# A change to a kernel

A Trainium2 kernel in Tile for eight cores. Each change is traced through the code before it is run; then its result is given, and at the end why.

## The inputs

From the reference program:

~~~python
D_MODEL = 1024
BATCH = 1
SEQ = 512
DEPTH = 2
GRID_W = 64
CTX_LEN = 256
EPS = 1e-6
GDN_HEADS = 8
GDN_DK = 64
GDN_DV = 64
GDN_KEY_W = GDN_HEADS * GDN_DK
GDN_VAL_W = GDN_HEADS * GDN_DV
CONV_W = 2 * GDN_KEY_W + GDN_VAL_W
CONV_K = 5
CHUNK = 64
MLA_HEADS = 8
QK_NOPE = 64
QK_ROPE = 32
V_DIM = 64
Q_LORA = 256
KV_LORA = 128
ROPE_THETA = 10000.0
AXIS_DIM = QK_ROPE // 2
Q_BLOCK = 128
MIX_WIDTH = GDN_VAL_W + MLA_HEADS * V_DIM
FFN_HIDDEN = -(-8 * D_MODEL // (3 * 256)) * 256
IN_SPLITS = (CONV_W, GDN_VAL_W, 2 * GDN_HEADS, 2 * GDN_HEADS, Q_LORA, KV_LORA, QK_ROPE)
IN_COLS = sum(IN_SPLITS)
kernel_name = 'hybrid_gdn_mla_dit_block'
_drawn_inputs = setup_float32
def setup_float32(seed: int = 0) -> dict:
    key = jax.random.key(0)
    ks = jax.random.split(key, 24)
    f32 = jnp.float32
    def nrm(k, shape, fan_in, scale=1.0):
        return jax.random.normal(k, shape, f32) * (scale * fan_in ** -0.5)
    def gain(k, shape):
        return 1.0 + 0.02 * jax.random.normal(k, shape, f32)
    dt = jnp.exp(jax.random.uniform(ks[9], (DEPTH, 2, GDN_HEADS), f32, math.log(1e-3), math.log(1e-1)))
    return {
        'x': jax.random.normal(ks[0], (BATCH, SEQ, D_MODEL), f32),
        'c': jax.random.normal(ks[1], (BATCH, D_MODEL), f32),
        'ctx': jax.random.normal(ks[2], (BATCH, CTX_LEN, D_MODEL), f32),
        'c_ctx': jax.random.normal(ks[3], (D_MODEL,), f32),
        'w_mod': nrm(ks[4], (DEPTH, D_MODEL, 6 * D_MODEL), D_MODEL, 0.5),
        'b_mod': 0.02 * jax.random.normal(ks[5], (DEPTH, 6 * D_MODEL), f32),
        'norm1_g': gain(ks[6], (DEPTH, D_MODEL)),
        'norm2_g': gain(ks[7], (DEPTH, D_MODEL)),
        'w_in': nrm(ks[8], (DEPTH, D_MODEL, IN_COLS), D_MODEL),
        'conv_w': nrm(ks[10], (DEPTH, CONV_K, CONV_W), CONV_K),
        'a_log': jnp.log(jax.random.uniform(ks[11], (DEPTH, 2, GDN_HEADS), f32, 1.0, 16.0)),
        'dt_bias': dt + jnp.log(-jnp.expm1(-dt)),
        'gdn_norm_g': gain(ks[12], (DEPTH, GDN_DV)),
        'q_norm_g': gain(ks[13], (DEPTH, Q_LORA)),
        'w_uq': nrm(ks[14], (DEPTH, Q_LORA, MLA_HEADS * (QK_NOPE + QK_ROPE)), Q_LORA),
        'kv_norm_g': gain(ks[15], (DEPTH, KV_LORA)),
        'w_ukv': nrm(ks[16], (DEPTH, KV_LORA, MLA_HEADS * (QK_NOPE + V_DIM)), KV_LORA),
        'w_out': nrm(ks[17], (DEPTH, MIX_WIDTH, D_MODEL), MIX_WIDTH),
        'w_gate': nrm(ks[18], (DEPTH, D_MODEL, FFN_HIDDEN), D_MODEL),
        'w_up': nrm(ks[19], (DEPTH, D_MODEL, FFN_HIDDEN), D_MODEL),
        'w_down': nrm(ks[20], (DEPTH, FFN_HIDDEN, D_MODEL), FFN_HIDDEN),
        'final_norm_g': gain(ks[21], (D_MODEL,)),
    }
def setup_float32(seed=0):
    import zlib
    import numpy as np
    out = dict(_drawn_inputs(seed))
    spreads = {}
    factors = {'norm1_g': 8.0,
     'norm2_g': 6.546,
     'gdn_norm_g': 8.0,
     'q_norm_g': 8.0,
     'kv_norm_g': 8.0,
     'final_norm_g': 2.742}
    for name, (base, spread) in spreads.items():
        noise = np.random.default_rng([zlib.crc32(name.encode()), seed]).standard_normal(out[name].shape)
        drawn = base * np.exp(spread * noise) if base else spread * noise
        out[name] = __import__('jax').numpy.asarray(drawn.astype(out[name].dtype))
    for name, factor in factors.items():
        out[name] = (out[name] * factor).astype(out[name].dtype)
    return out
def setup_inputs():
    return {k: jnp.asarray(v).astype(jnp.bfloat16) for k, v in setup_float32(0).items()}
~~~

## The kernel

This version passes the check below. Parts that the changes do not touch are left out, as marked.

~~~python
import math
import numpy as np
import concourse.bass as bass
import concourse.kernels.custom_comms.mesh as mesh
import concourse.tile as tile
from concourse import mybir
ACT = mybir.ActivationFunctionType
OP = mybir.AluOpType
AX = mybir.AxisListType
F32 = mybir.dt.float32
BF = mybir.dt.bfloat16
HF = mybir.dt.float16
RG = [list(range(8))]
EPS = 1e-6
NT = 768
C = 64
NCH = 12
# ... lines 18 to 28 left out
def _tables():
# ... lines 30 to 32 left out
    ident = np.eye(128)
# ... lines 34 to 53 left out
    cs = np.concatenate([np.cos(an).T, np.sin(an).T], axis=0)
# ... lines 55 to 59 left out
def kernel(tc: tile.TileContext, ins: dict, outs: list) -> None:
    nc = tc.nc
    V, S, G, T = nc.vector, nc.scalar, nc.gpsimd, nc.tensor
    out = outs[0]
    t_f32, t_bf, t_cs, t_own = _tables()
    def bc(ap, shape):
        return ap.to_broadcast(shape)
    SYNC = mybir.DependencyInfo(mybir.DependencyClass.Sync, mybir.DependencyReason.DATA)
    NOSYNC = mybir.DependencyInfo(mybir.DependencyClass.NoSync, mybir.DependencyReason.DATA)
    def after(inst, prev, info=SYNC):
        tc.add_manual_dep(inst.ins, prev.ins.name, info, reason="order")
# ... lines 71 to 78 left out
    def act(dst, src, fn, **kw):
        i = S.activation(dst, src, fn, **kw)
        if fn in (ACT.Exp, ACT.Ln, ACT.Silu):
            if table["load"] is not None:
                after(i, table["load"], NOSYNC)
            table["used"].append(i)
        return i
    SILU, EXPLN = "silu_and_others", "natural_log_exp_and_others"
    with tc.sbuf_pool(name="w", bufs=1) as wp, tc.sbuf_pool(name="a", bufs=1) as ap_, tc.psum_pool(name="ps", bufs=1) as pp:
        def sb(name, shape, dt=None, bufs=1, pool=None, tag=None):
            dt = dt or (BF if pool is not None else HF)
            return (pool or ap_).tile(shape, dt, name=name, tag=tag or name, bufs=bufs)
        def pg_(name):
            return pp.tile([128, 512], F32, name=name, tag="g", bufs=4)
        def pm2(name):
            return pp.tile([128, 1024], F32, name=name, tag="m2", bufs=1)
        def pm1(name):
            return pp.tile([128, 512], F32, name=name, tag="m1", bufs=2)
        pid_s = nc.sync.partition_id()
# ... lines 98 to 102 left out
        wmA, wmB = {}, {}
        def load_sec(l, sec, issue):
            if sec < 2:
                if sec == 0:
                    wmA[l] = sb(f"wmA{l}", [128, 2, 8, 128], pool=wp, tag="wmA")
                dst = wmA[l][:, sec]
            else:
# ... lines 110 to 116 stand in the diff
        load_sec(0, 1, plain)
        vb = sb("vb", [96, 128], pool=wp)
        V.memset(vb[:], 0.0)
        xin = sb("xin", [96, 1024], pool=wp)
# ... lines 121 to 148 stand in the diff
            d, wi = W[l], ins["w_in"][l]
            d["qk"] = sb(f"wqk{l}", [128, 8, 128], pool=wp)
            d["zv"] = sb(f"wzv{l}", [128, 8, 128], pool=wp)
            for nm, o0, base in (("qk", 0, 0), ("qk", 64, 512), ("zv", 64, 1024), ("zv", 0, 1536)):
                issue(d[nm][:, :, o0:o0 + 64], kp(wi[:, bass.ds(pid_s * 64 + base, 64)]))
        def load_shared(l, issue):
            d, wi = W[l], ins["w_in"][l]
            d["ab"] = sb(f"wab{l}", [128, 8, 32], pool=wp)
            issue(d["ab"][:], kp(wi[:, 2048:2080]))
            d["m"] = sb(f"wm{l}", [128, 8, 448], pool=wp)
            issue(d["m"][:, :, 0:416], kp(wi[:, 2080:2496]))
        def load_mla(l, issue):
            d = W[l]
            d["uq"] = sb(f"wuq{l}", [128, 2, 128], pool=wp)
            issue(d["uq"][:, :, 0:96], kp(ins["w_uq"][l]))
            d["ukv"] = sb(f"wukv{l}", [128, 128], pool=wp)
            issue(d["ukv"][:], ins["w_ukv"][l])
        def rot(l, nm, lo):
            src = W[l][nm][:, :, lo:lo + 32].rearrange("p k (a h e) -> p k a h e", a=2, h=2)
            dst = W[l][nm][:, :, lo + 32:lo + 64].rearrange("p k (a h e) -> p k a h e", a=2, h=2)
# ... lines 169 to 171 left out
        def rot_m(l):
            rot(l, "m", 384)
        def rot_u(l):
            rot(l, "uq", 64)
        def load_out(l, issue):
            d = W[l]
            d["o"] = sb(f"wo{l}", [128, 8, 1024], pool=wp, tag="wo")
            for hq in range(2):
                for hf in range(2):
                    issue(d["o"][64 * hf:64 * hf + 64, 4 * hq:4 * hq + 4],
                          ins["w_out"][l, 512 * hf + 256 * hq:512 * hf + 256 * hq + 256, :].rearrange("(h p) n -> p h n", p=64))
        def load_ffn(l, issue):
            d = W[l]
            for nm, src in (("g", "w_gate"), ("u", "w_up")):
                d[nm] = sb(f"w{nm}{l}", [128, 8, 352], pool=wp, tag=f"w{nm}")
                for hk in range(2):
                    issue(d[nm][:, 4 * hk:4 * hk + 4], kp(ins[src][l, 512 * hk:512 * hk + 512, :]))
            d["d"] = sb(f"wd{l}", [128, 3, 1024], pool=wp, tag="wd")
            issue(d["d"][:, 0:2, :], kp(ins["w_down"][l, 0:256, :]))
            issue(d["d"][0:96, 2, :], ins["w_down"][l, 256:352, :])
        onesr = sb("onesr", [128, 128], pool=wp)
# ... lines 193 to 206 left out
        ident, same_b, strict_b, i2_b = cb[:, 0:128], cb[:, 128:256], cb[:, 256:320], cb[:, 320:384]
        levm = [cb[:, 384 + 64 * q_:448 + 64 * q_] for q_ in range(6)]
# ... lines 209 to 216 left out
        vec = sb("vec", [128, 96], F32, pool=wp)
# ... lines 218 to 223 left out
        mods = [{}, {}]
        def mod_stage(l, wt, s0, ns):
            mps = pm1("mps")
            for j in range(ns):
# ... lines 228 to 234 stand in the diff
            for j in range(ns):
                sec = s0 + j
                mv = allm[:, :, 2 * j:2 * j + 2]
# ... lines 238 to 264 stand in the diff
            T.matmul(xv[:, k, 0:96], xin[:, 128 * k:128 * k + 128], ident[0:96, 0:96], start=True, stop=True)
        xT = sb("xT", [128, 8, 96], F32)
        V.tensor_copy(xT[:], xv[:, :, 0:96])
# ... lines 268 to 294 stand in the diff
                for (o0, n, t), v, sem in zip(pieces, views, cc.sems):
                    cc.remote_dma_broadcast_einops(v, h[:, :, o0:o0 + n], remote_sem=sem, repeat="R p k t -> S p k R t")
                for (o0, n, t), sem in zip(pieces, cc.sems):
                    cc.wait_inc(sem, 16, acquire=[t[:]])
# ... lines 299 to 302 left out
        v1 = sb("v1", [128, 6, 128])
        V.memset(v1[:, :, 0:64], 1.0)
        Sst = sb("Sst", [128, NCH, 64])
# ... lines 306 to 311 left out
        def conv_diag(l):
            a = sb(f"dqk{l}", [128, 5, 128], pool=wp)
            b = sb(f"dv{l}", [128, 5, 64], pool=wp)
            for t in range(5):
                V.tensor_scalar(a[:, t, :], ident, vec[:, 60 + 5 * l + t:61 + 5 * l + t], None, op0=OP.mult)
                V.tensor_scalar(b[64:128, t, :], i2_b[64:128, :], vec[64:128, 70 + 5 * l + t:71 + 5 * l + t], None, op0=OP.mult)
            dqk.append(a)
            dv.append(b)
# ... lines 320 to 342 stand in the diff
            ops = pm2("ops")
            ov = ops[:, 0:512].rearrange("p (j t) -> p j t", t=128)
            if l == 0:
                rot_m(0)
# ... lines 347 to 380 left out
            lall = sb("lall", [128, 4, NT])
            lvx = lall[:, :, 0:512].rearrange("p j (r t) -> p j r t", t=64)
            lvc = lall[:, :, 512:768].rearrange("p j (r t) -> p j r t", t=32)
            with tc.collective(replica_groups=RG, shared_outs=[gr[:], lall[:]], sems=2) as cc:
                s0, s1 = cc.sems
                cc.remote_dma_broadcast_einops(gr[:], gts[:], remote_sem=s0, rearrange="R p S j -> S p R j")
                cc.remote_dma_broadcast_einops(lvx, lat[:, :, 0:64], remote_sem=s1, repeat="R p j t -> S p j R t")
                cc.remote_dma_broadcast_einops(lvc, lat[:, :, 64:96], remote_sem=s1, repeat="R p j t -> S p j R t")
                cc.wait_inc(s0, 16, acquire=[gr[:]])
                cc.wait_inc(s1, 32, acquire=[lall[:]])
            kT = lall[:, 3, :]
            ckv = lall[:, 2, :]
# ... lines 393 to 397 left out
            for o0, n, p0, hal in seg:
# ... lines 399 to 410 left out
                act(qks[:, o0:o0 + n], qkc[:, 0:n], ACT.Silu)
                vc = pg_("vc")
                for t in range(5):
                    T.matmul(vc[64:128, 0:n], dv[l][64:128, t, :], prev[64:128, p0 - 2 + t:p0 - 2 + t + n], start=t == 0, stop=t == 4)
# ... lines 415 to 430 stand in the diff
                sl = slice(o0, o0 + n)
                qsq = sb("qsq", [128, 512], BF, bufs=2)
                V.tensor_tensor(qsq[:, 0:n], qks[:, sl], qks[:, sl], op=OP.mult)
                qss = pg_("qss")
# ... lines 435 to 440 left out
            GB = sb("GB", [128, 2, NCH], F32)
            gv = gr[:].rearrange("p r (k d) -> p k r d", d=2)
            for d in range(2):
                V.tensor_copy(GB[64 * d:64 * d + 64, :, 0:8], gv[0:64, :, :, d])
# ... lines 445 to 450 stand in the diff
            gc_ = sb("gc_", [128, 5, NCH], F32)
            V.tensor_copy(gc_[:, 0, :], sp[:, 0:12])
            V.tensor_copy(gc_[:, 1, :], sp[:, 16:28])
            V.tensor_tensor(gc_[:, 3, :], gc_[:, 1, :], gc_[:, 0, :], op=OP.subtract)
# ... lines 455 to 457 left out
            def col(ap2, g):
                a, b = GRP[g]
                return bc(ap2[:, a:b].unsqueeze(2), B6)
            def msk(m):
                return bc(m.unsqueeze(1), B6)
            def v6(t):
                return t[:, 0:384].rearrange("p (c i) -> p c i", i=64)
            def fl(t):
# ... lines 466 to 486 stand in the diff
                kb = QK[64:128, 0, cl].rearrange("p (c i) -> p c i", i=64)
                qb = QK[64:128, 1, cl].rearrange("p (c i) -> p c i", i=64)
                vb_ = vs[64:128, cl].rearrange("p (c i) -> p c i", i=64)
                gb = pg_("gb")
                T.matmul(gb[:, 0:384], same_f, fl(gm[g]), start=True, stop=True)
                ers[g] = sb(f"er{g}", [128, 384])
                act(ers[g][:], gb[:, 0:384], ACT.Exp)
                X = sb(f"X{g}", B6, F32, tag=f"gm{g}")
                V.tensor_tensor(X[:], v6(gb), gmp[g][:], op=OP.subtract)
# ... lines 496 to 502 stand in the diff
                V.tensor_tensor(Nm[g][:], v6(gp), EN[g][:], op=OP.mult)
                R_[g] = g6("Rm", g, bufs=2)
# ... lines 505 to 514 stand in the diff
                kb = QK[64:128, 0, cl].rearrange("p (c i) -> p c i", i=64)
                qb = QK[64:128, 1, cl].rearrange("p (c i) -> p c i", i=64)
                vb_ = vs[64:128, cl].rearrange("p (c i) -> p c i", i=64)
                ktp = pg_("ktp")
# ... lines 519 to 526 left out
                S.copy(vt[g][:], v6(vtp))
                kqp = pg_("kqp")
                halves(lambda c, s: T.matmul(v6(kqp)[s, c, :], kb[:, c, :], qb[:, c, :], start=True, stop=True))
                PT[g] = g6("PT", g)
# ... lines 531 to 556 stand in the diff
                U[g] = g6("U", g)
                V.tensor_tensor(U[g][:], v6(up), col(GB[:, 1, :], g), op=OP.mult)
                wpp = pg_("wpp")
                halves(lambda c, s: T.matmul(v6(wpp)[s, c, :], R_[g][s, c, :], ke[g][s, c, :], start=True, stop=True))
                Wt[g] = g6("Wt", g)
                V.tensor_tensor(Wt[g][:], v6(wpp), col(GB[:, 1, :], g), op=OP.mult)
                mp = pg_("mp")
# ... lines 564 to 572 stand in the diff
                    c, cn = order[n][d], order[n + 1][d]
                    s = slice(64 * d, 64 * d + 64)
                    st = pg_("st")
# ... lines 576 to 591 stand in the diff
                for c in range(n // 64):
                    oo = op_[0:64, 64 * c:64 * c + 64]
                    T.matmul(oo, ck(U, al, c0 + c), ck(PT, al, c0 + c), start=True, stop=False)
                    T.matmul(oo, Sst[:, c0 + c, :], ck(Qt, al, c0 + c), start=False, stop=True)
                osq = sb("osq", [64, 512], BF)
                S.activation(osq[:, 0:n], op_[0:64, 0:n], ACT.Square)
                oss = pg_("oss")
                T.matmul(oss[0:64, 0:n], ones64[:], osq[:, 0:n], start=True, stop=True)
                ors = sb("ors", [64, 512], F32)
                rsqrt(ors[:, 0:n], oss[0:64, 0:n], 64)
# ... lines 602 to 690 stand in the diff
            if not last:
                hallx2 = sb("hallx", [128, 8, 512])
# ... lines 693 to 695 left out
                hallx2 = sb("hallx", [128, 8, 256])
# ... lines 697 to 699 left out
            for (o0, n), (_, _, hal) in zip(place, pieces):
                for ht in range(3):
                    m = 128 if ht < 2 else 96
                    pg = pg_("pg")
                    pu = pg if n == 256 else pg_("pu")
                    u0 = 256 if n == 256 else 0
                    for k in range(8):
                        T.matmul(pg[0:m, 0:n], w["g"][:, k, 128 * ht:128 * ht + m], hal[:, k, :], start=k == 0, stop=k == 7)
# ... lines 708 to 722 stand in the diff
                    for q_, (o0, n) in enumerate(place):
                        pd = pg_("pd")
                        for ht in range(3):
                            m = 128 if ht < 2 else 96
                            T.matmul(pd[:, 0:n], w["d"][0:m, ht, 128 * dt:128 * dt + 128], hh[0:m, ht, o0:o0 + n], start=ht == 0, stop=ht == 2)
                        dst = tok(fo, j, o0, n)
                        src = pd[:, 0:n].rearrange("p (s t) -> p s t", s=8)
                        gcol = md["g2"][:, dt, (1 if o0 == 512 else 0):(2 if o0 == 512 else 1)]
# ... lines 731 to 734 left out
                mesh.tile_mesh_einops_device(tc, fr[:, :, :, 0:nt], fo[:, :, :, 0:nt], rearrange="R p S k t -> S p R k t", replica_groups=RG)
                sm = pm1("sm")
                smv = sm[:, 0:192].rearrange("p (k t) -> p k t", t=96)[:, :, 0:nt]
# ... lines 738 to 754 stand in the diff
~~~

## The check

Each version is built for the chip and then run in the instruction-level simulator with its race detector on. The run must end, and the outputs must be finite and agree with the reference within bounds. A version can fail by a data race, a semaphore race, a deadlock, NaN or inf, wrong values, a read of memory that it has not written, or a refusal by the build. The simulator fills memory that was never written with NaN and refuses most reads of bytes that still belong to an earlier tile. Tile gives a tile its slot at its first write; tiles of one tag take their slots in the order in which the code first writes them, while other ready work may be reordered; a deadlock over slots is found when the kernel is built. The race detector takes semaphore waits and drains, with what follows from them, as order. Queue order serves between TensorE's matmuls and transposes, except in the row-tile case below; on another engine it does not order a compute instruction's write after an earlier compute instruction's read, whatever the distance. It also counts as data races, when nothing orders them, two engines on one PSUM bank and 32-partition quadrant, reads included; two matmuls from different row tiles of one tiling mode into one bank and quadrant; and two Pool instructions in which different Q7 cores both read or both write the same 16 partitions, the cores being counted from each operand's start partition. A wait on an engine's compute instruction covers its earlier compute instructions. Most reads of SBUF or PSUM bytes last written under another tensor's name are refused, padding included.

## Change 1, to the kernel above

~~~diff
--- before.py
+++ after.py
@@ -110,7 +110,7 @@
                 if sec == 2:
                     wmB[l] = sb(f"wmB{l}", [128, 4, 8, 128], pool=wp, tag="wmB")
                 dst = wmB[l][:, sec - 2]
-            issue(dst, ins["w_mod"][l][:, bass.ds(pid_s * 128 + 1024 * sec, 128)].rearrange("(k p) c -> p k c", p=128))
+            return issue(dst, ins["w_mod"][l][:, bass.ds(pid_s * 128 + 1024 * sec, 128)].rearrange("(k p) c -> p k c", p=128))
         def plain(dst, src):
             return nc.sync.dma_start(out=dst, in_=src)
         load_sec(0, 0, plain)
@@ -121,28 +121,32 @@
         q = nc.scalar
         q.dma_start(out=xin[0:64, :], in_=ins["x"][0, :, :])
         q.dma_start(out=xin[64:96, :], in_=ins["ctx"][0, :, :])
+        nc.sync.dma_start(out=vb[40:52, :], in_=ins["b_mod"].rearrange("l (s q) -> (l s) q", q=1024)[:, bass.ds(pid_s * 128, 128)])
+        cw = ins["conv_w"].rearrange("l t c -> (l t) c")
+        nc.sync.dma_start(out=vb[60:70, 0:64], in_=cw[:, bass.ds(pid_s * 64, 64)])
+        nc.sync.dma_start(out=vb[60:70, 64:128], in_=cw[:, bass.ds(pid_s * 64 + 512, 64)])
+        nc.sync.dma_start(out=vb[70:80, 64:128], in_=cw[:, bass.ds(pid_s * 64 + 1024, 64)])
+        q = nc.gpsimd
         q.dma_start(out=vb[0:16, :], in_=ins["norm1_g"].rearrange("l (k p) -> (l k) p", p=128))
-        nc.sync.dma_start(out=vb[40:52, :], in_=ins["b_mod"].rearrange("l (s q) -> (l s) q", q=1024)[:, bass.ds(pid_s * 128, 128)])
         q.dma_start(out=vb[16:32, :], in_=ins["norm2_g"].rearrange("l (k p) -> (l k) p", p=128))
         q.dma_start(out=vb[32:40, :], in_=ins["final_norm_g"].rearrange("(k p) -> k p", p=128))
         q.dma_start(out=vb[52:56, :], in_=ins["q_norm_g"].rearrange("l (k p) -> (l k) p", p=128))
         q.dma_start(out=vb[56:58, :], in_=ins["kv_norm_g"][:, :])
         q.dma_start(out=vb[58:60, 0:64], in_=ins["gdn_norm_g"][:, :])
-        cw = ins["conv_w"].rearrange("l t c -> (l t) c")
-        nc.sync.dma_start(out=vb[60:70, 0:64], in_=cw[:, bass.ds(pid_s * 64, 64)])
-        nc.sync.dma_start(out=vb[60:70, 64:128], in_=cw[:, bass.ds(pid_s * 64 + 512, 64)])
-        nc.sync.dma_start(out=vb[70:80, 64:128], in_=cw[:, bass.ds(pid_s * 64 + 1024, 64)])
         vrow = sb("vrow", [1, 64], pool=wp)
         q.dma_start(out=vrow[:, 0:32], in_=ins["a_log"].rearrange("l d h -> (l d h)").unsqueeze(0))
         q.dma_start(out=vrow[:, 32:64], in_=ins["dt_bias"].rearrange("l d h -> (l d h)").unsqueeze(0))
         W = [{}, {}]
-        pend = []
-        def bulk(dst, src):
-            i = nc.sync.dma_start(out=dst, in_=src)
-            if len(pend) >= 2:
-                after(i, pend[-2])
-            pend.append(i)
-            return i
+        def gated(first):
+            seen = [first]
+            def issue(dst, src):
+                i = nc.sync.dma_start(out=dst, in_=src)
+                after(i, seen[0] if len(seen) < 3 else seen[-2])
+                if len(seen) in (2,):
+                    after(i, seen[0])
+                seen.append(i)
+                return i
+            return issue
         def kp(a):
             return a.rearrange("(k p) c -> p k c", p=128)
         def load_head(l, issue):
@@ -228,7 +232,7 @@
                 for k in range(8):
                     T.matmul(mps[:, 2 * j:2 * j + 2], wt[:, j, k, :], scT[:, :, k], start=k == 0, stop=k == 7)
             mine = sb(f"mmine{l}{s0}", [128, 2 * ns], F32)
-            trig = V.tensor_tensor(mine[:].rearrange("p (j c) -> p j c", c=2), mps[:, 0:2 * ns].rearrange("p (j c) -> p j c", c=2),
+            V.tensor_tensor(mine[:].rearrange("p (j c) -> p j c", c=2), mps[:, 0:2 * ns].rearrange("p (j c) -> p j c", c=2),
                                    bc(vec[:, 40 + 6 * l + s0:40 + 6 * l + s0 + ns].unsqueeze(2), [128, ns, 2]), op=OP.add)
             allm = sb(f"mall{l}{s0}", [128, 8, 2 * ns], F32)
             mesh.tile_mesh_allgather_device(tc, allm[:], mine[:], "R p f -> S p R f", replica_groups=RG)
@@ -238,27 +242,24 @@
                 if sec in (1, 4):
                     nm, gcol = ("A1", 8 * l) if sec == 1 else ("A2", 16 + 8 * l)
                     A = sb(f"{nm}{l}", [128, 8, 2], F32)
-                    V.scalar_tensor_tensor(A[:], in0=mv, scalar=1.0, in1=bc(vec[:, gcol:gcol + 8].unsqueeze(2), [128, 8, 2]), op0=OP.add, op1=OP.mult)
+                    i = V.scalar_tensor_tensor(A[:], in0=mv, scalar=1.0, in1=bc(vec[:, gcol:gcol + 8].unsqueeze(2), [128, 8, 2]), op0=OP.add, op1=OP.mult)
                     mods[l][nm] = A
+                    ret = i
+                elif sec in (0, 3):
+                    B = sb(f"B{sec}{l}", [128, 8, 2])
+                    ret = V.tensor_copy(B[:], mv)
+                    mods[l]["sh1" if sec == 0 else "sh2"] = B
                 else:
-                    mods[l][{0: "sh1", 2: "g1", 3: "sh2", 5: "g2"}[sec]] = mv
-            return trig
-        trig = mod_stage(0, wmA[0], 0, 2)
-        def gated(first):
-            st = {"n": 0}
-            def issue(dst, src):
-                i = nc.sync.dma_start(out=dst, in_=src)
-                if st["n"] == 0:
-                    after(i, first)
-                st["n"] += 1
-                pend.append(i)
-                return i
-            return issue
-        load_head(0, gated(trig))
+                    mods[l]["g1" if sec == 2 else "g2"] = mv
+            return ret
+        load_shared(0, plain)
+        g0 = gated(mod_stage(0, wmA[0], 0, 2))
+        load_head(0, g0)
         cf = sb("cf", list(t_f32.shape), F32, pool=wp)
         same_f, ublk_f, u2_f, maskpos_f, i2_f = cf[:, 0:128], cf[:, 128:256], cf[:, 256:320], cf[:, 320:384], cf[:, 384:448]
         cs = sb("cs", [128, 512], F32, pool=wp)
         cso = sb("cso", [128, 96], F32, pool=wp)
+        g0(cso[64:128, :], nc.inline_tensor(t_own, name="tab_own")[:, bass.ds(pid_s * 96, 96)])
         xps = pm2("xps")
         xv = xps[:].rearrange("p (k t) -> p k t", t=128)
         for k in range(8):
@@ -268,27 +269,33 @@
         def rsqrt(dst, src, n, bias=0.0):
             act(dst, src, ACT.Ln, bias=epsb[0:n, :])
             act(dst, dst, ACT.Exp, scale=-0.5, bias=bias)
-        def norm_mod(A, B, nt, dst):
-            sq = sb("sq", [128, 8, 96], BF)
-            S.activation(sq[:, :, 0:nt], xT[:, :, 0:nt], ACT.Square)
-            ss = pm1("ss")
-            for k in range(8):
-                T.matmul(ss[:, 0:nt], onesr[:], sq[:, k, 0:nt], start=k == 0, stop=k == 7)
-            rs = sb("rs", [128, 96], F32)
-            rsqrt(rs[:, 0:nt], ss[:, 0:nt], 128)
-            hx = sb("hx", [128, 8, 96], F32)
-            parts = ([(64, 32, 1)] if nt == 96 else []) + [(0, 64, 0)]
-            for o0, n, c in parts:
-                sc = bc(A[:, :, c:c + 1], [128, 8, n]) if A is not None else bc(vec[:, 32:40].unsqueeze(2), [128, 8, n])
-                V.tensor_tensor(hx[:, :, o0:o0 + n], xT[:, :, o0:o0 + n], sc, op=OP.mult)
-            for o0, n, c in parts:
-                r_ = bc(rs[:, o0:o0 + n].unsqueeze(1), [128, 8, n])
-                if B is None:
-                    i = V.tensor_tensor(dst[:, :, o0:o0 + n], hx[:, :, o0:o0 + n], r_, op=OP.mult)
-                else:
-                    V.tensor_tensor(hx[:, :, o0:o0 + n], hx[:, :, o0:o0 + n], r_, op=OP.mult)
-                    i = V.tensor_tensor(dst[:, :, o0:o0 + n], hx[:, :, o0:o0 + n], bc(B[:, :, c:c + 1], [128, 8, n]), op=OP.add)
-            return i
+        def halves_of(nt):
+            return [(64, 32, 1), (0, 64, 0)] if nt == 96 else [(0, 32, 0), (32, 32, 0)]
+        class Norm:
+            def __init__(self, nt, A=None, B=None):
+                self.nt, self.A, self.B = nt, A, B
+                self.sq = sb("sq", [128, 8, 96], BF)
+                self.ss = pm2("ss")
+                self.hx = sb("hx", [128, 8, 96], F32)
+            def feed(self, lo, hi):
+                nt, ks = self.nt, slice(lo, hi)
+                S.activation(self.sq[:, ks, 0:nt], xT[:, ks, 0:nt], ACT.Square)
+                for k in range(lo, hi):
+                    T.matmul(self.ss[:, 0:nt], onesr[:], self.sq[:, k, 0:nt], start=k == 0, stop=k == 7)
+                for o0, n, c in ([(64, 32, 1)] if nt == 96 else []) + [(0, 64, 0)]:
+                    sc = self.A[:, ks, c:c + 1] if self.A is not None else vec[:, 32 + lo:32 + hi].unsqueeze(2)
+                    V.tensor_tensor(self.hx[:, ks, o0:o0 + n], xT[:, ks, o0:o0 + n], bc(sc, [128, hi - lo, n]), op=OP.mult)
+            def finish(self, dst):
+                nt = self.nt
+                rs = sb("rs", [128, 96], F32)
+                rsqrt(rs[:, 0:nt], self.ss[:, 0:nt], 128)
+                for o0, n, c in halves_of(nt):
+                    r_ = bc(rs[:, o0:o0 + n].unsqueeze(1), [128, 8, n])
+                    d = dst[:, :, o0:o0 + n]
+                    i = V.tensor_tensor(d, self.hx[:, :, o0:o0 + n], r_, op=OP.mult)
+                    if self.B is not None:
+                        i = V.tensor_tensor(d, d, bc(self.B[:, :, c:c + 1], [128, 8, n]), op=OP.add)
+                return i
         def gather_tokens(h, pieces):
             views = [t[:].rearrange("p k (r t) -> p k r t", t=n) for _, n, t in pieces]
             with tc.collective(replica_groups=RG, shared_outs=[t[:] for _, _, t in pieces], sems=len(pieces)) as cc:
@@ -320,23 +327,24 @@
         GRP = ((6, 12), (0, 6))
         B6 = [128, 6, 64]
         scale = 96.0 ** -0.5
-        def layer(l):
+        def layer(l, norm1):
             last = l == 1
             w = W[l]
             md = mods[l]
             nq = 512 if last else NT
             nt = 64 if last else 96
             h = sb("h", [128, 8, 96])
-            hi = norm_mod(md["A1"], md["sh1"], 96, h[:])
+            hi = norm1.finish(h[:])
             hallc = sb("hallc", [128, 8, 256])
             hallx = sb("hallx", [128, 8, 512])
             gather_tokens(h, [(64, 32, hallc), (0, 64, hallx)])
             if l == 0:
-                g0 = gated(hi)
-                load_shared(0, g0)
-                g0(cso[64:128, :], nc.inline_tensor(t_own, name="tab_own")[:, bass.ds(pid_s * 96, 96)])
-                g0(cf[:], nc.inline_tensor(t_f32, name="tab_f32")[:])
+                g1 = gated(hi)
+                g1(cf[:], nc.inline_tensor(t_f32, name="tab_f32")[:])
+                load_mla(0, g1)
+                g1(cs[64:128, :], nc.inline_tensor(t_cs, name="tab_cs")[:])
                 conv_diag(0)
+                conv_diag(1)
             ogt = pm1("ogt")
             for k in range(8):
                 T.matmul(ogt[0:96, 0:32], h[:, k, :], w["ab"][:, k, :], start=k == 0, stop=k == 7)
@@ -415,16 +423,83 @@
                 act(vs[64:128, o0:o0 + n], vc[64:128, 0:n], ACT.Silu)
             use_table(EXPLN)
             if l == 0:
-                g1 = gated(i)
-                load_mla(0, g1)
                 rot_u(0)
-                g1(cs[64:128, :], nc.inline_tensor(t_cs, name="tab_cs")[:])
+                g2 = gated(i)
                 for sec in range(2, 6):
-                    load_sec(0, sec, bulk)
-                load_out(0, bulk)
-                load_ffn(0, bulk)
-                load_sec(1, 0, bulk)
-                load_sec(1, 1, bulk)
+                    load_sec(0, sec, g2)
+                load_out(0, g2)
+                load_sec(1, 0, g2)
+                load_sec(1, 1, g2)
+                load_ffn(0, g2)
+                load_shared(1, g2)
+                load_head(1, g2)
+                load_mla(1, g2)
+            else:
+                load_ffn(1, gated(i))
+            yS = sb("yS", [128, 8, 96])
+            def mla():
+                for o0, n in ((0, 512), (512, 256)):
+                    knp = pm1("knp")
+                    T.matmul(knp[0:64, 0:n], w["ukv"][:, 0:64], ckv[:, o0:o0 + n], start=True, stop=True)
+                    S.copy(kT[0:64, o0:o0 + n], knp[0:64, 0:n])
+                yield
+                vp = pm1("vp")
+                for kt in range(6):
+                    T.matmul(vp[:, 64 * kt:64 * kt + 64], ckv[:, 128 * kt:128 * kt + 128], w["ukv"][:, 64:128], start=True, stop=True)
+                S.copy(v1[:, :, 64:128], vp[:, 0:384].rearrange("p (k c) -> p k c", c=64))
+                yield
+                qT = sb("qT", [128, NT])
+                for o0, n in ((0, 512), (512, 256)):
+                    if o0 >= nq:
+                        continue
+                    qp_ = pm1("qp_")
+                    for k in range(2):
+                        T.matmul(qp_[:, 0:n], w["uq"][:, k, :], lall[:, k, o0:o0 + n], start=k == 0, stop=k == 1)
+                    if o0 == 0:
+                        qrt = sb("qrt", [128, 512], F32, tag="rd")
+                        V.tensor_tensor(qrt[64:128, :], qp_[64:128, 0:512], cs[64:128, :], op=OP.mult)
+                        V.tensor_tensor(qT[64:96, 0:512], qrt[64:96, :], qrt[96:128, :], op=OP.add)
+                        S.mul(qT[0:64, o0:o0 + n], qp_[0:64, 0:n], scale)
+                    else:
+                        S.mul(qT[0:96, o0:o0 + n], qp_[0:96, 0:n], scale)
+                    yield
+                mxb = sb("mxb", [128, 6], BF)
+                blocks = [(0, 512, range(6))] + ([] if last else [(512, 256, range(4, 6))])
+                for lo, nqq, kts in blocks:
+                    for qt in range(lo // 128, (lo + nqq) // 128):
+                        sp_ = pm2("sp_")
+                        qsl = qT[0:96, 128 * qt:128 * qt + 128]
+                        if lo == 0:
+                            T.matmul(sp_[:, 0:512], qsl, kT[0:96, 0:512], start=True, stop=True)
+                        T.matmul(sp_[:, 512:768], qsl, kT[0:96, 512:768], start=True, stop=True)
+                        V.reduce_max(mxb[:, qt:qt + 1], sp_[:, lo:768], axis=AX.X)
+                        yield
+                    rowp = pm1("rowp")
+                    for qt in range(lo // 128, (lo + nqq) // 128):
+                        T.matmul(rowp[0:1, 128 * qt - lo:128 * qt - lo + 128], mxb[:, qt:qt + 1], ident, start=True, stop=True)
+                    S.mul(qT[96:97, lo:lo + nqq], rowp[0:1, 0:nqq], -1.0)
+                for lo, nqq, kts in blocks:
+                    ov_ = pm1("ov_")
+                    for i_, kt in enumerate(kts):
+                        sT = pm1("sT") if i_ % 2 else pm2("sT")
+                        T.matmul(sT[:, 0:nqq], kT[0:97, 128 * kt:128 * kt + 128], qT[0:97, lo:lo + nqq], start=True, stop=True)
+                        pT = sb("pT", [128, 512], bufs=3)
+                        act(pT[:, 0:nqq], sT[:, 0:nqq], ACT.Exp)
+                        T.matmul(ov_[:, 0:nqq], v1[:, kt, :], pT[:, 0:nqq], start=i_ == 0, stop=i_ == len(kts) - 1)
+                        yield
+                    rd = sb("rd", [128, 512], F32)
+                    act(rd[64:128, 0:nqq], ov_[0:64, 0:nqq], ACT.Ln)
+                    act(rd[64:128, 0:nqq], rd[64:128, 0:nqq], ACT.Exp, scale=-1.0)
+                    tl = nqq // 8
+                    o0 = 0 if lo == 0 else 64
+                    V.tensor_tensor(yS[64:128, :, o0:o0 + tl], ov_[64:128, 0:nqq].rearrange("p (s t) -> p s t", t=tl),
+                                    rd[64:128, 0:nqq].rearrange("p (s t) -> p s t", t=tl), op=OP.mult)
+                    yield
+            steps = mla()
+            def adv(n=1):
+                for _ in range(n):
+                    next(steps, None)
+            adv(2)
             V.tensor_scalar(zg[:], zg[:], vec[0:64, 58 + l:59 + l], None, op0=OP.mult)
             QK = sb("QK", [128, 2, NT])
             for o0, n, p0, hal in seg:
@@ -445,6 +520,7 @@
                 for e in range(2):
                     V.tensor_copy(GB[64 * d + 32 * e:64 * d + 32 * e + 32, :, 8:12],
                                   gv[64:96].rearrange("p k (c e) d -> p k c e d", e=2)[:, :, :, e, d])
+            adv(2 if not last else 1)
             sp = pm1("sp")
             T.matmul(sp[:, 0:12], ublk_f, GB[:, 0, :], start=True, stop=True)
             T.matmul(sp[:, 16:28], same_f, GB[:, 0, :], start=True, stop=True)
@@ -466,21 +542,21 @@
                 return t[:].rearrange("p c i -> p (c i)")
             def g6(name, g, dt=None, bufs=1):
                 return sb(f"{name}{g}", B6, dt, bufs=bufs)
-            gm, gmp, mN, glI = {}, {}, {}, {}
+            gm, gmp, glI = {}, {}, {}
+            bh = sb("bh", [128, NCH])
+            V.tensor_copy(bh[:], GB[:, 1, :])
             for g in range(2):
                 gm[g] = g6("gm", g, F32)
                 G.tensor_tensor(gm[g][:], col(GB[:, 0, :], g), msk(u2_f), op=OP.mult)
                 gmp[g] = g6("gmp", g, F32)
                 G.tensor_tensor(gmp[g][:], col(gc_[:, 0, :], g), msk(maskpos_f), op=OP.add)
-                mN[g] = g6("mN", g)
-                G.tensor_tensor(mN[g][:], col(GB[:, 1, :], g), msk(strict_b), op=OP.mult)
             def halves(fn):
                 for c in range(6):
                     for d in range(2):
                         fn(c, slice(64 * d, 64 * d + 64))
             id64 = ident[64:128, 64:128]
             EP, EN, qg, ke, kg, vt, Nm, PT = {}, {}, {}, {}, {}, {}, {}, {}
-            U, Wt, MT, Qt, R_, T_, ers = {}, {}, {}, {}, {}, {}, {}
+            U, Wt, MT, Qt, R_, T_, ers, Nl = {}, {}, {}, {}, {}, {}, {}, {}
             for g in range(2):
                 a, b = GRP[g]
                 cl = slice(64 * a, 64 * b)
@@ -496,7 +572,7 @@
                 EP[g] = g6("EP", g)
                 act(EP[g][:], X[:], ACT.Exp)
                 EN[g] = sb(f"EN{g}", B6, tag=f"Wt{g}")
-                V.tensor_tensor(EN[g][:], EP[g][:], mN[g][:], op=OP.mult)
+                V.tensor_tensor(EN[g][:], EP[g][:], col(bh, g), op=OP.mult)
                 gp = pg_("gp")
                 halves(lambda c, s: T.matmul(v6(gp)[s, c, :], kb[:, c, :], kb[:, c, :], start=True, stop=True))
                 Nm[g] = g6("Nm", g)
@@ -505,10 +581,14 @@
                 T_[g] = g6("Tm", g, bufs=2)
                 V.tensor_tensor(R_[g][:], Nm[g][:], msk(levm[0]), op=OP.mult)
                 V.tensor_tensor(R_[g][:], R_[g][:], msk(i2_b), op=OP.add)
-                zp = pg_("zp")
-                halves(lambda c, s: T.matmul(v6(zp)[s, c, :], Nm[g][s, c, :], ident[s, s], start=True, stop=True))
-                V.tensor_tensor(T_[g][:], v6(zp), msk(levm[0]), op=OP.mult)
-                V.tensor_tensor(T_[g][:], T_[g][:], msk(i2_b), op=OP.add)
+                tp = pg_("tp")
+                halves(lambda c, s: T.matmul(v6(tp)[s, c, :], R_[g][s, c, :], ident[s, s], start=True, stop=True))
+                S.copy(T_[g][:], v6(tp))
+                adv()
+                Nl[g] = {}
+                for lv in range(1, 6):
+                    Nl[g][lv] = g6("Nl", g, bufs=3)
+                    (V if lv < 3 else G).tensor_tensor(Nl[g][lv][:], Nm[g][:], msk(levm[lv]), op=OP.mult)
             for g in range(2):
                 a, b = GRP[g]
                 cl = slice(64 * a, 64 * b)
@@ -531,26 +611,27 @@
                 V.tensor_tensor(PT[g][:], v6(kqp), EP[g][:], op=OP.mult)
                 qg[g] = g6("qg", g)
                 V.tensor_tensor(fl(qg[g]), QK[:, 1, cl], ers[g][:], op=OP.mult)
+                adv()
                 glI[g] = g6("glI", g)
                 G.tensor_tensor(glI[g][:], col(gc_[:, 4, :], g), msk(i2_f), op=OP.mult)
             for lv in range(1, 6):
                 for g in range(2):
                     zp = pg_("zp")
-                    halves(lambda c, s: T.matmul(v6(zp)[s, c, :], Nm[g][s, c, :], T_[g][s, c, :], start=True, stop=True))
+                    halves(lambda c, s: T.matmul(v6(zp)[s, c, :], Nl[g][lv][s, c, :], T_[g][s, c, :], start=True, stop=True))
                     Z = g6("Z", g, bufs=2)
-                    V.tensor_tensor(Z[:], v6(zp), msk(levm[lv]), op=OP.mult)
-                    rp = pg_("rp")
-                    T.matmul(rp[:, 0:384], ident, fl(R_[g]), start=True, stop=False, skip_group_check=True)
-                    halves(lambda c, s: T.matmul(v6(rp)[s, c, :], Z[s, c, :], R_[g][s, c, :], start=False, stop=c == 5, skip_group_check=True))
-                    R2 = g6("Rm", g, bufs=2)
-                    S.copy(R2[:], v6(rp))
+                    V.tensor_tensor(Z[:], v6(zp), msk(i2_b), op=OP.add)
                     if lv < 5:
                         tp = pg_("tp")
                         halves(lambda c, s: T.matmul(v6(tp)[s, c, :], R_[g][s, c, :], Z[s, c, :], start=True, stop=True))
                         T2 = g6("Tm", g, bufs=2)
-                        V.tensor_tensor(T2[:], v6(tp), T_[g][:], op=OP.add)
+                        S.copy(T2[:], v6(tp))
                         T_[g] = T2
+                    rp = pg_("rp")
+                    halves(lambda c, s: T.matmul(v6(rp)[s, c, :], Z[s, c, :], R_[g][s, c, :], start=True, stop=True))
+                    R2 = g6("Rm", g, bufs=2)
+                    S.copy(R2[:], v6(rp))
                     R_[g] = R2
+                    adv()
             for g in range(2):
                 up = pg_("up")
                 halves(lambda c, s: T.matmul(v6(up)[s, c, :], R_[g][s, c, :], vt[g][s, c, :], start=True, stop=True))
@@ -564,9 +645,19 @@
                 halves(lambda c, s: T.matmul(v6(mp)[s, c, :], Wt[g][s, c, :], kg[g][s, c, :], start=True, stop=True))
                 MT[g] = g6("MT", g)
                 V.tensor_tensor(MT[g][:], glI[g][:], v6(mp), op=OP.subtract)
+                qp = pg_("qp")
+                halves(lambda c, s: T.matmul(v6(qp)[s, c, :], Wt[g][s, c, :], PT[g][s, c, :], start=True, stop=True))
+                Qt[g] = g6("Qt", g)
+                V.tensor_tensor(Qt[g][:], qg[g][:], v6(qp), op=OP.subtract)
+                adv()
             def ck(d, s, c):
                 g = 0 if c >= 6 else 1
                 return d[g][s, c - GRP[g][0], :]
+            mod_stage(l, wmB[l], 2, 4)
+            if l == 0:
+                mod_stage(1, wmA[1], 0, 2)
+                for sec in range(2, 6):
+                    wl = load_sec(1, sec, g2)
             order = [(8 + n, 11 - n) for n in range(4)] + [(n, 7 - n) for n in range(8)]
             for n in range(11):
                 for d in range(2):
@@ -576,16 +667,8 @@
                     T.matmul(st[s, 0:64], ck(kg, s, c), ck(U, s, c), start=True, stop=n == 0)
                     if n:
                         T.matmul(st[s, 0:64], ck(MT, s, c), Sst[s, c, :], start=False, stop=True)
-                    if d == 0:
-                        V.tensor_copy(Sst[s, cn, :], st[s, 0:64])
-                    else:
-                        S.copy(Sst[s, cn, :], st[s, 0:64])
-            for g in range(2):
-                qp = pg_("qp")
-                halves(lambda c, s: T.matmul(v6(qp)[s, c, :], Wt[g][s, c, :], PT[g][s, c, :], start=True, stop=True))
-                Qt[g] = g6("Qt", g)
-                V.tensor_tensor(Qt[g][:], qg[g][:], v6(qp), op=OP.subtract)
-            yS = sb("yS", [128, 8, 96])
+                    V.tensor_copy(Sst[s, cn, :], st[s, 0:64])
+                adv()
             al = slice(0, 128)
             for o0, n, c0, tl, y0 in (((512, 256, 8, 32, 64),) if not last else ()) + ((0, 512, 0, 64, 0),):
                 op_ = pg_("op_")
@@ -602,89 +685,26 @@
                 V.tensor_tensor(ors[:, 0:n], op_[0:64, 0:n], ors[:, 0:n], op=OP.mult)
                 V.tensor_tensor(yS[0:64, :, y0:y0 + tl], ors[:, 0:n].rearrange("p (s t) -> p s t", t=tl),
                                 zg[:, o0:o0 + n].rearrange("p (s t) -> p s t", t=tl), op=OP.mult)
-            for o0, n in ((0, 512), (512, 256)):
-                knp = pm1("knp")
-                T.matmul(knp[0:64, 0:n], w["ukv"][:, 0:64], ckv[:, o0:o0 + n], start=True, stop=True)
-                S.copy(kT[0:64, o0:o0 + n], knp[0:64, 0:n])
-            vp = pm1("vp")
-            for kt in range(6):
-                T.matmul(vp[:, 64 * kt:64 * kt + 64], ckv[:, 128 * kt:128 * kt + 128], w["ukv"][:, 64:128], start=True, stop=True)
-            V.tensor_copy(v1[:, :, 64:128], vp[:, 0:384].rearrange("p (k c) -> p k c", c=64))
-            qT = sb("qT", [128, NT])
-            for o0, n in ((0, 512), (512, 256)):
-                if o0 >= nq:
-                    continue
-                qp_ = pm1("qp_")
-                for k in range(2):
-                    T.matmul(qp_[:, 0:n], w["uq"][:, k, :], lall[:, k, o0:o0 + n], start=k == 0, stop=k == 1)
-                S.mul(qT[0:64, o0:o0 + n], qp_[0:64, 0:n], scale)
-                if o0 == 0:
-                    qrt = sb("qrt", [128, 512], F32, tag="rd")
-                    V.tensor_tensor(qrt[64:128, :], qp_[64:128, 0:512], cs[64:128, :], op=OP.mult)
-                    V.tensor_tensor(qT[64:96, 0:512], qrt[64:96, :], qrt[96:128, :], op=OP.add)
-                else:
-                    V.tensor_scalar(qT[64:96, 512:768], qp_[64:96, 0:256], scale, None, op0=OP.mult)
-            mx = sb("mx", [128, 6], F32)
-            mxb = sb("mxb", [128, 6], BF)
-            for lo, nqq, kts in ((0, 512, range(6)), (512, 256, range(4, 6))):
-                if lo >= nq:
-                    continue
-                for qt in range(lo // 128, (lo + nqq) // 128):
-                    sp_ = pm2("sp_")
-                    qsl = qT[0:96, 128 * qt:128 * qt + 128]
-                    if lo == 0:
-                        T.matmul(sp_[:, 0:512], qsl, kT[0:96, 0:512], start=True, stop=True)
-                    T.matmul(sp_[:, 512:768], qsl, kT[0:96, 512:768], start=True, stop=True)
-                    V.reduce_max(mx[:, qt:qt + 1], sp_[:, lo:768], axis=AX.X)
-                    V.tensor_scalar(mxb[:, qt:qt + 1], mx[:, qt:qt + 1], -1.0, None, op0=OP.mult)
-                rowp = pm1("rowp")
-                for qt in range(lo // 128, (lo + nqq) // 128):
-                    T.matmul(rowp[0:1, 128 * qt - lo:128 * qt - lo + 128], mxb[:, qt:qt + 1], ident, start=True, stop=True)
-                S.copy(qT[96:97, lo:lo + nqq], rowp[0:1, 0:nqq])
-                ov_ = pm1("ov_")
-                for i_, kt in enumerate(kts):
-                    sT = pm2("sT")
-                    T.matmul(sT[:, 0:nqq], kT[0:97, 128 * kt:128 * kt + 128], qT[0:97, lo:lo + nqq], start=True, stop=True)
-                    pT = sb("pT", [128, 512], bufs=3)
-                    act(pT[:, 0:nqq], sT[:, 0:nqq], ACT.Exp)
-                    T.matmul(ov_[:, 0:nqq], v1[:, kt, :], pT[:, 0:nqq], start=i_ == 0, stop=i_ == len(kts) - 1)
-                rd = sb("rd", [128, 512], F32)
-                act(rd[64:128, 0:nqq], ov_[0:64, 0:nqq], ACT.Ln)
-                act(rd[64:128, 0:nqq], rd[64:128, 0:nqq], ACT.Exp, scale=-1.0)
-                tl = nqq // 8
-                o0 = 0 if lo == 0 else 64
-                V.tensor_tensor(yS[64:128, :, o0:o0 + tl], ov_[64:128, 0:nqq].rearrange("p (s t) -> p s t", t=tl),
-                                rd[64:128, 0:nqq].rearrange("p (s t) -> p s t", t=tl), op=OP.mult)
-            if l == 0:
-                mod_stage(0, wmB[0], 2, 4)
-                mod_stage(1, wmA[1], 0, 2)
-                for sec in range(2, 6):
-                    load_sec(1, sec, bulk)
-                mod_stage(1, wmB[1], 2, 4)
-                load_shared(1, bulk)
-                load_head(1, bulk)
-                load_mla(1, bulk)
-                rot_m(1)
-                rot_u(1)
-                conv_diag(1)
-                load_out(1, bulk)
-                load_ffn(1, bulk)
+            adv(40)
             yr = sb("yr", [128, 8, 96])
             mesh.tile_mesh_einops_device(tc, yr[:, :, 0:nt], yS[:, :, 0:nt], rearrange="R p S t -> S p R t", replica_groups=RG)
-            yp = pm2("yp")
-            yv = yp[:].rearrange("p (k t) -> p k t", t=128)
-            for dt in range(8):
-                for hd in range(8):
-                    T.matmul(yv[:, dt, 0:nt], w["o"][:, hd, 128 * dt:128 * dt + 128], yr[:, hd, 0:nt], start=hd == 0, stop=hd == 7)
-            yg = sb("hx", [128, 8, 96], F32)
-            parts = [(0, 64, 0)] + ([] if last else [(64, 32, 1)])
+            yv = []
+            for hk in range(2):
+                yp = pg_("yp")
+                yv.append(yp[:, 0:384].rearrange("p (k t) -> p k t", t=96))
+                for dt in range(4):
+                    for hd in range(8):
+                        T.matmul(yv[hk][:, dt, 0:nt], w["o"][:, hd, 512 * hk + 128 * dt:512 * hk + 128 * dt + 128], yr[:, hd, 0:nt], start=hd == 0, stop=hd == 7)
+            norm2 = Norm(nt, md["A2"], md["sh2"])
             for hk in range(2):
                 ks = slice(4 * hk, 4 * hk + 4)
-                for o0, n, c in parts:
-                    V.tensor_tensor(yg[:, ks, o0:o0 + n], yv[:, ks, o0:o0 + n], bc(md["g1"][:, ks, c:c + 1], [128, 4, n]), op=OP.mult)
-                V.tensor_tensor(xT[:, ks, 0:nt], xT[:, ks, 0:nt], yg[:, ks, 0:nt], op=OP.add)
+                yg = sb("yg", [128, 4, 96], F32)
+                for o0, n, c in [(0, 64, 0)] + ([] if last else [(64, 32, 1)]):
+                    V.tensor_tensor(yg[:, :, o0:o0 + n], yv[hk][:, :, o0:o0 + n], bc(md["g1"][:, ks, c:c + 1], [128, 4, n]), op=OP.mult)
+                V.tensor_tensor(xT[:, ks, 0:nt], xT[:, ks, 0:nt], yg[:, :, 0:nt], op=OP.add)
+                norm2.feed(4 * hk, 4 * hk + 4)
             h2 = sb("h", [128, 8, 96])
-            norm_mod(md["A2"], md["sh2"], nt, h2[:, :, 0:nt])
+            norm2.finish(h2)
             use_table(SILU)
             hallc2 = sb("hallc", [128, 8, 256])
             hh = sb("hh", [128, 3, NT])
@@ -708,15 +728,18 @@
                     for k in range(8):
                         T.matmul(pu[0:m, u0:u0 + n], w["u"][:, k, 128 * ht:128 * ht + m], hal[:, k, :], start=k == 0, stop=k == 7)
                     sg = sb("sg", [128, 512], bufs=2)
-                    act(sg[0:m, 0:n], pg[0:m, 0:n], ACT.Silu)
+                    i = act(sg[0:m, 0:n], pg[0:m, 0:n], ACT.Silu)
+                    if not last and (o0, ht) == (0, 0):
+                        load_out(1, gated(i))
                     V.tensor_tensor(hh[0:m, ht, o0:o0 + n], sg[0:m, 0:n], pu[0:m, u0:u0 + n], op=OP.mult)
             use_table(EXPLN)
             def tok(t, j, o0, n):
                 if not last:
                     return t[:, :, j, 64:96] if o0 else t[:, :, j, 0:64]
                 return t[:, :, j, 32:64] if o0 else t[:, :, j, 0:32]
+            nxt = Norm(64) if last else Norm(96, mods[1]["A1"], mods[1]["sh1"])
             for pc in range(4):
-                fo = sb("fo", [128, 8, 2, 96], bufs=2)
+                fo = sb("fo", [128, 8, 2, 96], tag="QK" if pc % 2 else "fo")
                 fr = sb("fr", [128, 8, 2, 96], bufs=2)
                 for j in range(2):
                     dt = 2 * pc + j
@@ -738,17 +761,26 @@
                 for r in range(8):
                     T.matmul(smv, ident, fr[:, r, :, 0:nt], start=r == 0, stop=r == 7)
                 V.tensor_tensor(xT[:, 2 * pc:2 * pc + 2, 0:nt], xT[:, 2 * pc:2 * pc + 2, 0:nt], smv, op=OP.add)
-        layer(0)
-        layer(1)
+                nxt.feed(2 * pc, 2 * pc + 2)
+            return nxt
+        norm1 = Norm(96, mods[0]["A1"], mods[0]["sh1"])
+        norm1.feed(0, 8)
+        fin = layer(1, layer(0, norm1))
         hf = sb("hf", [128, 8, 96], BF)
-        norm_mod(None, None, 64, hf[:, :, 0:64])
-        fp = pm1("fp")
-        for k in range(8):
+        fin.finish(hf)
+        fp = [pg_("fp"), pg_("fp")]
+        fs = sb("fs", [128, 512], BF)
+        fall = sb("fall", [128, 2, 8, 256], BF, tag="hallx")
+        for k in (0, 1, 4, 5, 2, 3, 6, 7):
             hs = slice(64 * (k // 4), 64 * (k // 4) + 64)
-            T.matmul(fp[hs, 128 * (k % 4):128 * (k % 4) + 128], hf[:, k, 0:64], ident, start=True, stop=True)
-        fs = sb("fs", [128, 512], BF)
-        V.tensor_copy(fs[:], fp[:])
-        fall = sb("fall", [128, 8, 512], BF, tag="hallx")
-        mesh.tile_mesh_allgather_device(tc, fall[:], fs[:], "R p f -> S p R f", replica_groups=RG)
-        for hv in range(2):
-            nc.sync.dma_start(out=out[0, :, 512 * hv:512 * hv + 512].rearrange("(r t) c -> t r c", t=64), in_=fall[64 * hv:64 * hv + 64])
+            T.matmul(fp[k % 4 // 2][hs, 128 * (k % 2):128 * (k % 2) + 128], hf[:, k, 0:64], ident, start=True, stop=True)
+        with tc.collective(replica_groups=RG, shared_outs=[fall[:]], sems=2) as cc:
+            for e in range(2):
+                (S.copy if e else V.tensor_copy)(fs[:, 256 * e:256 * e + 256], fp[e][:, 0:256])
+                cc.remote_dma_broadcast_einops(fall[:, e], fs[:, 256 * e:256 * e + 256], remote_sem=cc.sems[e], repeat="R p f -> S p R f")
+            for e in range(2):
+                cc.wait_inc(cc.sems[e], 16, acquire=[fall[:, e]])
+        for e in range(2):
+            for hv in range(2):
+                c0 = 512 * hv + 256 * e
+                (nc.sync if hv else nc.scalar).dma_start(out=out[0, :, c0:c0 + 256].rearrange("(r t) c -> t r c", t=64), in_=fall[64 * hv:64 * hv + 64, e])
~~~

### Trace

1. Hunks in order.
- `load_sec` now returns the DMA.
- The `vb` row loads are split between `nc.sync` and `nc.gpsimd`; `bulk`/`pend` go; `gated` keeps a `seen` list.
- `mod_stage` returns its last V op; sections 0 and 3 are copied to new `B{sec}{l}` tiles. `load_shared(0)` moves to the start; `cso` joins `g0`.
- `norm_mod` becomes class `Norm` with `sq`, `hx` and `ss = pm2("ss")` (tag m2).
- `layer` takes `norm1`; `cf`, `load_mla(0)` and `cs` go on `g1`; both `conv_diag` calls run in layer 0.
- `g2` issues the layer 0 bulk loads and layer 1's shared, head and mla loads. MLA becomes generator `mla()`, stepped by `adv`.
- `bh` replaces `mN`; `Nl` (bufs=3 per group) holds level-masked `Nm`. The Newton step is rewritten around `Z + I`.
- `qp`/`Qt` move up; the state copy is always V.
- The old end-of-MLA block is deleted. `yp` becomes two g tiles, and `yg` gets its own tag.
- `load_out(1)` moves to the FFN; `fo` alternates tags; the final gather is split in two.

2. `vb` rows. `V.memset(vb[:], 0.0)` stays ahead of every row load in the code, so each DMA has a tracked write-after-write edge. Rows 0:40 and 52:60 come from gpsimd, 40:52 and 60:80 from sync, with no overlap. That is closed by the memset and by disjoint rows.

3. `gated`. For trip 1, `seen=[first]`, so the DMA waits for `first`. On trip 2 `len` is 2, and both edges go to `seen[0]`. On trip 3 `seen[-2]` is the first DMA. On trip n it is DMA n-2. Every edge points backward in the code, so no cycle arises.

4. Does m2, with one slot, lock up now that `ss` lives across several feeds? In `layer(0)`, `norm1.ss` is written by eight matmuls and read by `rsqrt` in `finish`. Only after that is `ops` first written, followed by `sp_` and even-numbered `sT`. `norm2.ss` is first written after `adv(40)`. `nxt.ss` is first written in `nxt.feed(0, 2)`, after `norm2.finish`. Between feeds only `pd` (g) and `sm` (m1) are used, and neither has tag m2. The accumulation runs k = 0 to 7 in one bank with no other group in that bank, so its `start=k == 0` clear harms nothing; the Trainium skill's PSUM page says a first matmul clears written bits over the whole bank.

5. Slots of m1 (two). `ov_` keeps one slot over six kt trips, and odd `sT` uses the other; `sp` comes before them in the code and `mps` after. Each of those is released by its own reader, none of which needs `ov_`. `mps` needs `wmB[l]`, loaded through `g2`, whose gate is the `i` set before MLA began. No circle is found.

6. `Nl`: five levels in three slots. Level 4 of g=0 needs level 1 of g=0 to have been read by `zp` at lv=1. That matmul needs `T_[0]` and the V-written `Nl[0][1]`. Level 5 needs the lv=2 read, which as data needs lv=1 outputs of g=0 only. Level 3 of g=1 comes behind them in the code, and lv=1 and 2 of g=0 do not use it. So a schedule exists. The Pool operands are all SBUF (`Nm`, `levm`), which Pool may access.

7. Algebra of the new Newton step. With `Z = Nl^T T + I`, `rp = Z^T R` contains R plus the correction, and `tp = R^T Z` contains T plus its correction, given T = R^T. That matches the former identity-matmul sum and `tp + T_`. The initial `T_` is now the transpose of `R_`. EN lacks the strict mask, but every use goes through `levm`. The values should agree.

8. Now the deleted block. It held `mod_stage(0, wmB[0], 2, 4)`, `mod_stage(1, wmA[1], 0, 2)`, four `load_sec(1, ...)`, `mod_stage(1, wmB[1], 2, 4)`, `load_shared(1)`, `load_head(1)`, `load_mla(1)`, `rot_m(1)`, `rot_u(1)`, `conv_diag(1)`, `load_out(1)` and `load_ffn(1)`. Where does each go?
- `mod_stage(l, wmB[l], 2, 4)` covers both layers; `mod_stage(1, wmA[1], 0, 2)` and the sections reappear after `ck`.
- shared, head and mla are in the `g2` list; `conv_diag(1)` is beside `conv_diag(0)`; `load_out(1)` and `load_ffn(1)` have new homes.
- `rot_m(1)` and `rot_u(1)` appear on no added line.

9. Does a printed line still run them for layer 1? The surviving calls are `if l == 0:` / `rot_m(0)` and, under the next `if l == 0:`, `rot_u(0)`. The matching `else:` contains only `load_ffn(1, gated(i))`. Lines 347 to 380 and 399 to 410 are left out, but the earlier version made both layer 1 calls explicitly in the block now gone.

10. What do they write? `rot_u(l)` is `rot(l, "uq", 64)`, with `dst = W[l][nm][:, :, lo + 32:lo + 64]`, so columns 96:128. `load_mla` fills `d["uq"][:, :, 0:96]` of a `[128, 2, 128]` tile. Tile `wuq1` has its own tag, so columns 96:128 of both k rows have no remaining printed writer. For `wm1`, shape `[128, 8, 448]`, the load fills 0:416 and `rot_m` would fill 416:448.

11. Who reads them in layer 1? In `mla()`, `T.matmul(qp_[:, 0:n], w["uq"][:, k, :], lall[:, k, o0:o0 + n], ...)` takes all 128 columns as the stationary operand, for k = 0 and 1, o0 = 0. Columns 96:128 produce `qp_[96:128]`, which feeds `qrt[96:128]` and then `qT[64:96]`. That read happens on every schedule. The readers of `wm1` columns 416:448 fall in unprinted lines, but they would come even earlier in layer 1, before the `lall` gather.

12. Remaining places. `fo` under tag QK is 8·2·96 = 1536 fp16 elements, 3072 bytes, as is `QK` at 2·768; QK's last reads precede the FFN. `fp` is two g tiles: k order 0, 1, 4, 5 fills `fp[0]` columns 0:256 in both partition halves, and 2, 3, 6, 7 fill `fp[1]`. Each output column range matches `c0 = 512*hv + 256*e`. These hold.

13. Weighing: the scheduling changes in steps 3 to 6 close, and the algebra holds. The lost `rot_m(1)`/`rot_u(1)` leaves weight columns that layer 1's matmuls read without any write. The simulator's NaN fill would also carry into the scores, but the read of never-written memory comes first. The forecast is a failure by an unwritten read in layer 1, with NaN as its symptom.

Verdict before the run: it reads memory that it has not written, or goes out of bounds (chance of passing: 5 in 100).

### Result

The version read memory that it had not written, or went out of bounds.

~~~text
concourse.bass_interp.WorkerFailure: Worker process crashed during simulation: 1 (exit code 1), 2 (exit code 1), 3 (exit code 1), 4 (exit code 1), 5 (exit code 1), 6 (exit code 1), 7 (exit code 1), 8 (exit code 1)
Worker 1 raised RuntimeError: Attempt to read data for sbuf tensor wm1_474 (id: 68) accessed memory that's partially uninitialized
(The other workers' errors are in this exception's `raised`, and on stderr.)
~~~

## Trying a fix

Steps 8 to 11 found this fault: the deleted block took `rot_m(1)` and `rot_u(1)` with it. The message names `wm1_474`, the layer 1 tile whose columns 416:448 only `rot_m(1)` fills; `wuq1` columns 96:128 have the same gap. Both calls must return after their loads.

~~~diff
--- before.py
+++ after.py
@@ -659,4 +659,6 @@
                 for sec in range(2, 6):
                     wl = load_sec(1, sec, g2)
+                rot_m(1)
+                rot_u(1)
             order = [(8 + n, 11 - n) for n in range(4)] + [(n, 7 - n) for n in range(8)]
             for n in range(11):
~~~

`load_shared(1, g2)` and `load_mla(1, g2)` precede the restored calls, and layer 1 reads both tiles after them, so columns 416:448 and 96:128 gain their writer. The gated loads wait only for earlier work, so no slot circle should arise, and neither tile grows. The first crash may still have hidden a race or a value fault in the rebuilt norm, the Newton steps or the split final gather; the algebra of those holds, which favours a pass. Chance of passing: 77 in 100.

The patched version passed the check.

The run confirms that no unwritten read remains and that the outputs agree within the check's bounds; the patched version was not run on a chip. The patch cures the fault: both rotations are computed again, it adds no manual edge, and no part of the change is given up. Directly after `load_mla(1, g2)` would also serve by the code. `rot_u(1)` was not tested alone. The line of layer 1 that reads `wm1` is left out; that it comes after the calls follows from `layer(1, layer(0, norm1))`.

## Why change 1 failed

The deciding rule is the check's refusal to read memory that was never written. A partly filled tile falls under it as soon as a plain matmul's input operand spans the columns without a writer. The reader of `wm1` is in left-out lines, likely the matmuls producing `lat`. Before the change, the same two calls in the deleted block protected these columns.

A chip would be harmed too (not run). The refusal belongs to the simulator, and the code shows the rotated weights are never computed, so leftover bytes would enter layer 1's product.

The trace in hindsight. The forecast was right. Steps 8 and 9 decided it, by listing the deleted block's calls and finding no new home for two of them. Step 11 placed the `wm1` read earlier than the `wuq1` read, and the message names `wm1`. Step 13's "with NaN as its symptom" proved false: the run ended in a refusal of the read, and the message shown reports no NaN. The `wm1` reader in step 11 rested on left-out lines. So did step 7's claim that masking through `levm` replaces the strict mask, because the tables are not printed; the patched version bears it out within the check's bounds. Step 5's gate `i` also rests on left-out lines: no printed line before `g2 = gated(i)` in `layer` sets that `i`. The slot doubts of steps 4 to 6 are settled for the simulator: a slot deadlock is found at the build, and the patched version was built and ran to its end. The second gap, in `wuq1`, is not named in the message shown; the patched version closes it with `rot_u(1)`.

To carry over. When a change deletes a block and scatters its calls, match every deleted call to a new place, or show that nothing needs it any more. For a tile that a load fills only in part, add up which columns each remaining writer covers before the first read, and compare them with the columns that are read.
